# Modulated residual block: gated FFN, pooling plus state-space mixer, gated FFN, norm

A Trainium2 kernel in Tile, and a series of changes to it. Each change is traced through the code, then its result is given.

The kernel keeps the residual stream `x` in SBUF as eight 128-partition slices of 512 tokens and adds to it a gated FFN, a mixer of window pooling and a state-space scan, and a second gated FFN. SP streams weights through `w_raw`; ScalarE and VectorE split each into a rounded part `hi` and a remainder `lo`, and TensorE adds three products per tile into PSUM banks. Modulation rows in `self.mod` and `self.gs` come from `ada_first` for the first norm and from the generator `ada_rest`, which `pump` advances between matmul groups. `big`, `tmp`, the weight tags and the PSUM tags are fixed rings of slots. Tile derives the waits from the order in which the code reads and writes each tile.

## The inputs

The reference program's inputs, by name, type and shape:

~~~text
x: float32 [1, 512, 1024]
c: float32 [1, 1024]
w_ada: float32 [1, 1024, 9216]
b_ada: float32 [1, 9216]
norm_g: float32 [1, 3, 1024]
ffn1_in: float32 [1, 1024, 5632]
ffn1_out: float32 [1, 2816, 1024]
w_in: float32 [1, 1024, 4632]
w_pool: float32 [1, 4, 128, 128]
pool_scale: float32 [1, 512]
conv_w: float32 [1, 4, 2560]
conv_b: float32 [1, 2560]
dt_bias: float32 [1, 24]
a_log: float32 [1, 24]
d_skip: float32 [1, 24]
ssm_norm_g: float32 [1, 1536]
w_out: float32 [1, 2048, 1024]
ffn2_in: float32 [1, 1024, 5632]
ffn2_out: float32 [1, 2816, 1024]
final_g: float32 [1024]
~~~

## The kernel

This version passes the check below.

~~~python
from contextlib import ExitStack
import numpy as np
import concourse.bass as bass
import concourse.tile as tile
from concourse import mybir
F32 = mybir.dt.float32
F32R = mybir.dt.float32r
I32 = mybir.dt.int32
AF = mybir.ActivationFunctionType
ALU = mybir.AluOpType
PSUM = bass.MemoryType.PSUM
P = 128
NT = 512
HT = 256
KD = 8
NPAIR = 22
PORTIONS = ((0, 8), (8, 16), (16, 22))
NHEAD = 24
NG = 4
NCHK = 4
EPS = 1e-5
NSTART = 3
RING = 6
RAW = 3
NBIG = 44
NTMP = 8
FULL = (0, NT)
HALVES = ((0, HT), (HT, NT))
C_C = 0
C_BADA = 8
C_NG = C_BADA + 72
C_FG = C_NG + 24
C_CW = C_FG + 8
C_CB = C_CW + 80
C_PS = C_CB + 20
C_SG = C_PS + 4
C_DS = C_SG + 12
C_DTB = C_DS + 12
C_AL = C_DTB + NHEAD
C_ID = C_AL + NHEAD
NVEC = C_ID + P
K_TRI = 0
K_MASK = 128
K_CNT = 640
K_SEL = 656
NCONST = K_SEL + NHEAD
class Weights:
    def __init__(self, nc, pool, units):
        self.nc, self.pool, self.units = nc, pool, units
        self.tiles = []
        self.used = 0
    def ensure(self, upto):
        nc = self.nc
        while len(self.tiles) < min(upto, len(self.units)):
            _, ap, n = self.units[len(self.tiles)]
            raw = self.pool.tile([P, 1024], F32, name="w_raw", tag="w_raw", bufs=RAW)
            lo = self.pool.tile([P, 1024], F32R, name="w_lo", tag="w_lo", bufs=RING)
            hi = self.pool.tile([P, 1024], F32R, name="w_hi", tag="w_hi", bufs=RING)
            nc.sync.dma_start(out=raw[:, :n], in_=ap)
            nc.scalar.copy(out=hi[:, :n], in_=raw[:, :n])
            nc.vector.tensor_tensor(out=lo[:, :n], in0=raw[:, :n], in1=hi[:, :n].bitcast(F32), op=ALU.subtract)
            self.tiles.append((hi, lo))
    def take(self, keys, ahead=RING):
        i = self.used
        self.ensure(max(i + len(keys), i + ahead))
        for j, key in enumerate(keys):
            assert self.units[i + j][0] == key, (self.units[i + j][0], key)
        self.used = i + len(keys)
        out = self.tiles[i:i + len(keys)]
        for j in range(i, i + len(keys)):
            self.tiles[j] = None
        return out
class Block:
    def __init__(self, ctx, tc, a):
        self.tc, self.nc, self.a = tc, tc.nc, a
        self.sb = ctx.enter_context(tc.tile_pool(name="sb", bufs=1))
        self.ps = ctx.enter_context(tc.tile_pool(name="ps", bufs=1, space=PSUM))
        self.W = Weights(self.nc, self.sb, self.plan())
        self.pending = None
    def big(self, dt=F32):
        return self.sb.tile([P, NT], dt, name="big", tag="big", bufs=NBIG)
    def tmp(self, dt=F32):
        return self.sb.tile([P, NT], dt, name="tmp", tag="tmp", bufs=NTMP)
    def bank(self, tag="mm"):
        return self.ps.tile([P, NT], F32, name="ps_" + tag, tag=tag, bufs={"mm": 4, "t": 2, "y": 2}[tag])
    def plan(self):
        a = self.a
        u = [(("s", k), a["w1s"][k], NSTART * 256) for k in range(KD)]
        def ffn(f, first):
            for pi, (p0, p1) in enumerate(PORTIONS):
                for j in range(max(p0, first), p1):
                    for ab in range(2):
                        u.append((("in", f, j, ab), a["ffn%d_in" % f][2 * j + ab], 1024))
                for m in range(KD):
                    u.append((("out", f, pi, m), a["ffn%d_out" % f][m, :, p0 * P:p1 * P], (p1 - p0) * P))
        def mix(t):
            u.append((("mix", t), a["w_in"][t], 1024))
        ffn(1, NSTART)
        for t in range(4):
            mix(t)
        u.append((("dt",), a["w_dt"], KD * NHEAD))
        for step in self.mixer_steps():
            if step[0] in ("conv", "z"):
                for t in self.mix_tiles(*step):
                    mix(t)
            elif step[0] == "out":
                k0, k1 = step[1], step[2]
                for m in range(KD):
                    u.append((("mo", k0, m), a["w_out"][m, :, k0 * P:k1 * P], (k1 - k0) * P))
        ffn(2, 0)
        return u
    @staticmethod
    def mixer_steps():
        return (("conv", 0), ("z", 0), ("ssd", 0), ("conv", 1), ("z", 1), ("out", 0, 7), ("ssd", 1),
                ("conv", 2), ("z", 2), ("ssd", 2), ("conv", 3), ("z", 3), ("ssd", 3), ("out", 7, 13), ("out", 13, 16))
    @staticmethod
    def mix_tiles(kind, g):
        if kind == "z":
            return [4 + 3 * g + i for i in range(3)]
        return [28 + g, 32 + g] + [16 + 3 * g + i for i in range(3)]
    def mm3(self, ps, w, wc, act, sl, first, last, mcols=P):
        hi, lo = w
        ahi, alo = act
        n = sl[1] - sl[0]
        s = slice(*sl)
        c = slice(wc * mcols, (wc + 1) * mcols)
        o = ps[0:mcols, 0:n]
        T = self.nc.tensor
        T.matmul(o, lhsT=hi[:, c], rhs=ahi[:, s], start=first, stop=False)
        T.matmul(o, lhsT=hi[:, c], rhs=alo[:, s], start=False, stop=False)
        T.matmul(o, lhsT=lo[:, c], rhs=ahi[:, s], start=False, stop=last)
    def split(self, src, hi, lo, sl=FULL):
        s = slice(*sl)
        n = sl[1] - sl[0]
        self.nc.scalar.copy(out=hi[:, s], in_=src[:, :n])
        self.nc.vector.tensor_tensor(out=lo[:, s], in0=src[:, :n], in1=hi[:, s].bitcast(F32), op=ALU.subtract)
    def rstd(self, acc, sl, count, act=False):
        nc, V = self.nc, self.nc.vector
        n = sl[1] - sl[0]
        ps = self.bank("t")
        nc.tensor.matmul(ps[:, :n], lhsT=self.ones, rhs=acc[:, sl[0]:sl[1]], start=True, stop=True)
        v, y, t, u = (self.tmp()[:, :n] for _ in range(4))
        V.tensor_scalar(out=v, in0=ps[:, :n], scalar1=1.0 / count, scalar2=EPS, op0=ALU.mult, op1=ALU.add)
        if act:
            nc.scalar.activation(out=u, in_=ps[:, :n], func=AF.Ln, scale=1.0 / count, bias=self.eps)
            nc.scalar.activation(out=y, in_=u, func=AF.Exp, scale=-0.5)
        else:
            V.tensor_scalar(out=y.bitcast(I32), in0=v.bitcast(I32), scalar1=-0.5, scalar2=float(0x5F3759DF),
                            op0=ALU.mult, op1=ALU.add)
            V.tensor_tensor(out=t, in0=y, in1=y, op=ALU.mult)
            V.tensor_tensor(out=t, in0=t, in1=v, op=ALU.mult)
            V.tensor_scalar(out=u, in0=t, scalar1=0.375, scalar2=-1.25, op0=ALU.mult, op1=ALU.add)
            V.tensor_tensor(out=u, in0=u, in1=t, op=ALU.mult)
            V.scalar_tensor_tensor(out=y, in0=u, scalar=1.875, in1=y, op0=ALU.add, op1=ALU.mult)
        V.tensor_tensor(out=t, in0=y, in1=y, op=ALU.mult)
        V.scalar_tensor_tensor(out=t, in0=t, scalar=-0.5, in1=v, op0=ALU.mult, op1=ALU.mult)
        V.scalar_tensor_tensor(out=y, in0=t, scalar=1.5, in1=y, op0=ALU.add, op1=ALU.mult)
        return y
    def square_into(self, src, sl, acc, first):
        s = slice(*sl)
        if first:
            self.nc.scalar.activation(out=acc[:, s], in_=src, func=AF.Square)
            return
        q = self.tmp()[:, :sl[1] - sl[0]]
        self.nc.scalar.activation(out=q, in_=src, func=AF.Square)
        self.nc.vector.tensor_tensor(out=acc[:, s], in0=acc[:, s], in1=q, op=ALU.add)
    def ada_load(self, k):
        ws = []
        for q in range(4):
            w = self.big()
            self.nc.sync.dma_start(out=w, in_=self.a["ada0"][k, q])
            ws.append(w)
        self.W.ensure(k + 1)
        return ws
    def ada_first(self, k, ws):
        nc = self.nc
        pa = self.bank("t")
        for d in range(KD):
            o = 32 * (d % 4)
            nc.tensor.matmul(pa[o:o + 32, 0:HT], lhsT=self.sc32[:, d, :],
                             rhs=ws[d // 2][:, (d % 2) * HT:(d % 2 + 1) * HT], start=d < 4, stop=d >= 4)
        row = self.tmp()
        nc.scalar.copy(out=row[:, :HT], in_=pa[:, :HT])
        pt = self.bank("t")
        for j in range(2):
            nc.tensor.transpose(out=pt[:, j * P:(j + 1) * P], in_=row[:, j * P:(j + 1) * P], identity=self.ident)
        nc.vector.tensor_reduce(out=self.mod[:, 0:2, k],
                                in_=pt[:, :HT].rearrange("p (j q r) -> p j q r", j=2, r=32)[:, :, :, 0],
                                axis=mybir.AxisListType.X, op=ALU.add)
        nc.vector.tensor_tensor(out=self.mod[:, 0:2, k], in0=self.mod[:, 0:2, k], in1=self.bada[:, 0:2, k], op=ALU.add)
        nc.vector.scalar_tensor_tensor(out=self.gs[:, 0, k:k + 1], in0=self.mod[:, 1, k:k + 1], scalar=1.0,
                                       in1=self.ng[:, 0, k:k + 1], op0=ALU.add, op1=ALU.mult)
    def ada_rest(self):
        nc, V = self.nc, self.nc.vector
        for j in (2, 4, 3, 5, 7, 6, 8):
            row = None
            for h in range(2):
                acc = self.big()
                for q in range(KD):
                    w = self.big()
                    nc.sync.dma_start(out=w, in_=self.a["ada"][j - 2, h, q])
                    s = self.sc[:, q:q + 1]
                    if q == 0:
                        V.tensor_scalar(out=acc, in0=w, scalar1=s, scalar2=None, op0=ALU.mult)
                    else:
                        V.scalar_tensor_tensor(out=acc, in0=w, scalar=s, in1=acc, op0=ALU.mult, op1=ALU.add)
                    if q < KD - 1:
                        yield
                ps = self.bank("t")
                for i in range(4):
                    nc.tensor.matmul(ps[32 * i:32 * (i + 1), 0:P], lhsT=self.ones[:, 0:32],
                                     rhs=acc[:, i * P:(i + 1) * P], start=True, stop=True)
                row = self.tmp()
                nc.scalar.copy(out=row[:, 0:P], in_=ps[:, 0:P])
                for i in range(4):
                    o = 64 * h + 16 * i
                    nc.gpsimd.dma_start(out=self.mod[o:o + 16, j, :],
                                        in_=row[32 * i:32 * i + 1, 0:P].rearrange("o (p k) -> o p k", k=KD))
                if h == 0:
                    yield
            m = self.mod[:, j, :]
            V.tensor_tensor(out=m, in0=m, in1=self.bada[:, j, :], op=ALU.add)
            sub, typ = divmod(j, 3)
            if typ == 1:
                V.scalar_tensor_tensor(out=self.gs[:, sub, :], in0=m, scalar=1.0, in1=self.ng[:, sub, :],
                                       op0=ALU.add, op1=ALU.mult)
            elif typ == 2 and sub != 1:
                V.tensor_scalar(out=m, in0=m, scalar1=0.5, scalar2=None, op0=ALU.mult)
            yield
    def pump(self, n):
        for _ in range(n):
            next(self.bg, None)
    def modulate(self, sub, k, sl, rs, h):
        nc = self.nc
        n = sl[1] - sl[0]
        t = self.tmp()[:, :n]
        nc.vector.tensor_tensor(out=t, in0=self.x[:, k, sl[0]:sl[1]], in1=rs, op=ALU.mult)
        h32 = self.tmp()[:, :n]
        nc.scalar.activation(out=h32, in_=t, func=AF.Identity, scale=self.gs[:, sub, k:k + 1],
                             bias=self.mod[:, 3 * sub, k:k + 1])
        self.split(h32, h[k][0], h[k][1], sl)
    def new_h(self):
        return [(self.big(F32R), self.big(F32R)) for _ in range(KD)]
    def norm_h(self, sub, halves=HALVES):
        h = self.new_h()
        with self.tc.high_priority():
            for sl in halves:
                rs = self.rstd(self.sacc, sl, KD * P)
                for k in range(KD):
                    self.modulate(sub, k, sl, rs, h)
        return h
    def add_out(self, ps, m, sl, gate, stats):
        n = sl[1] - sl[0]
        xs = self.x[:, m, sl[0]:sl[1]]
        self.nc.vector.scalar_tensor_tensor(out=xs, in0=ps[:, :n], scalar=self.mod[:, gate, m:m + 1], in1=xs,
                                            op0=ALU.mult, op1=ALU.add)
        if stats:
            self.square_into(xs, sl, self.sacc, m == 0)
    def out_proj(self, keys, acts, gate, last, late):
        nk = len(acts)
        full = KD - late if last else KD
        for m in range(full):
            (w,) = self.W.take(keys[m:m + 1])
            ps = self.bank()
            for k in range(nk):
                self.mm3(ps, w, k, acts[k], FULL, k == 0, k == nk - 1)
            self.add_out(ps, m, FULL, gate, last)
            self.pump(3)
        if full == KD:
            return
        ws = self.W.take(keys[full:])
        for sl in HALVES:
            for m in range(full, KD):
                ps = self.bank()
                for k in range(nk):
                    self.mm3(ps, ws[m - full], k, acts[k], sl, k == 0, k == nk - 1)
                self.add_out(ps, m, sl, gate, True)
    def glu(self, pa, pb, sl, g):
        nc = self.nc
        n = sl[1] - sl[0]
        sa = self.tmp()[:, :n]
        nc.scalar.activation(out=sa, in_=pa[:, :n], func=AF.Silu)
        g32 = self.tmp()[:, :n]
        nc.vector.tensor_tensor(out=g32, in0=sa, in1=pb[:, :n], op=ALU.mult)
        self.split(g32, g[0], g[1], sl)
    def new_act(self):
        return self.big(F32R), self.big(F32R)
    def pair(self, f, j, h, g):
        wa, wb = self.W.take([("in", f, j, 0), ("in", f, j, 1)])
        pa, pb = self.bank(), self.bank()
        for ps, w in ((pa, wa), (pb, wb)):
            for k in range(KD):
                self.mm3(ps, w, k, h[k], FULL, k == 0, k == KD - 1)
        self.glu(pa, pb, FULL, g)
    def pairs_by_halves(self, f, js, h, gs):
        ws = self.W.take([("in", f, j, ab) for j in js for ab in range(2)])
        for sl in HALVES:
            pss = [self.bank() for _ in ws]
            for k in range(KD):
                for ps, w in zip(pss, ws):
                    self.mm3(ps, w, k, h[k], sl, k == 0, k == KD - 1)
            for i, g in enumerate(gs):
                self.glu(pss[2 * i], pss[2 * i + 1], sl, g)
    def ffn(self, f, h, gate, first, pumps):
        for pi, (p0, p1) in enumerate(PORTIONS):
            gs = {j: self.new_act() for j in range(p0, p1)} if pi else self.g0
            j = p0 if pi else first
            while j < p1:
                if f == 2 and j == 0:
                    self.pairs_by_halves(f, (0, 1), h, (gs[0], gs[1]))
                    j = 2
                    continue
                self.pair(f, j, h, gs[j])
                self.pump(pumps + (pi == 0))
                j += 1
            last = pi == len(PORTIONS) - 1
            self.out_proj([("out", f, pi, m) for m in range(KD)], [gs[j] for j in range(p0, p1)], gate, last, 4)
    def start(self):
        nc, sb, a = self.nc, self.sb, self.a
        V, S = nc.vector, nc.scalar
        vec = sb.tile([P, NVEC], F32, name="vec")
        cst = sb.tile([P, NCONST], F32, name="cst")
        self.wpool = sb.tile([P, NT], F32, name="wpool")
        self.x = sb.tile([P, KD, NT], F32, name="x")
        for k in range(KD):
            nc.sync.dma_start(out=self.x[:, k, :], in_=a["x"][:, k, :])
            if k == 0:
                nc.sync.dma_start(out=vec, in_=a["vec"])
        self.cst = cst
        self.vec = vec
        self.bada = vec[:, C_BADA:C_BADA + 72].rearrange("p (j k) -> p j k", k=KD)
        self.ng = vec[:, C_NG:C_NG + 24].rearrange("p (j k) -> p j k", k=KD)
        self.ident = vec[:, C_ID:C_ID + P]
        self.tri = cst[:, K_TRI:K_TRI + P]
        ones = sb.tile([P, P], F32, name="ones")
        V.memset(ones, 1.0)
        self.ones = ones
        self.eps = sb.tile([P, 1], F32, name="eps")
        V.memset(self.eps, EPS)
        self.sc = sb.tile([P, KD], F32, name="sc")
        S.activation(out=self.sc, in_=vec[:, C_C:C_C + KD], func=AF.Silu)
        self.sc32 = sb.tile([P, KD, 32], F32, name="sc32")
        V.tensor_copy(out=self.sc32, in_=self.sc.broadcast_to([P, KD, 32]))
        self.mod = sb.tile([P, 9, KD], F32, name="mod")
        self.gs = sb.tile([P, 3, KD], F32, name="gs")
        self.sacc = sb.tile([P, NT], F32, name="sacc")
        for k in range(KD):
            self.square_into(self.x[:, k, :], FULL, self.sacc, k == 0)
        rs = self.rstd(self.sacc, FULL, KD * P, act=True)
        h = self.new_h()
        pss = [self.bank() for _ in range(4)] + [self.bank("y") for _ in range(2)]
        loads = [self.ada_load(k) for k in range(2)]
        self.ada_first(0, loads[0])
        self.ada_first(1, loads[1])
        for k in range(KD):
            if k + 2 < KD:
                self.ada_first(k + 2, self.ada_load(k + 2))
            else:
                self.W.ensure(KD + 3 * (k + 3 - KD))
            (w,) = self.W.take([("s", k)], ahead=1)
            self.modulate(0, k, FULL, rs, h)
            for i in range(2 * NSTART):
                self.mm3(pss[i], w, i, h[k], FULL, k == 0, k == KD - 1)
        self.g0 = {j: self.new_act() for j in range(*PORTIONS[0])}
        for j in range(NSTART):
            self.glu(pss[2 * j], pss[2 * j + 1], FULL, self.g0[j])
        nc.sync.dma_start(out=cst, in_=a["cst"])
        nc.sync.dma_start(out=self.wpool, in_=a["w_pool"])
        self.bg = self.ada_rest()
        return h
    def mix_tile(self, t, h):
        (w,) = self.W.take([("mix", t)])
        ps = self.bank()
        for k in range(KD):
            self.mm3(ps, w, k, h[k], FULL, k == 0, k == KD - 1)
        return ps
    def pool_in(self, h):
        nc = self.nc
        ws = self.W.take([("mix", t) for t in range(4)])
        us = [self.big() for _ in range(4)]
        for sl in HALVES:
            pss = [self.bank() for _ in ws]
            for k in range(KD):
                for ps, w in zip(pss, ws):
                    self.mm3(ps, w, k, h[k], sl, k == 0, k == KD - 1)
            for ps, u in zip(pss, us):
                nc.scalar.copy(out=u[:, sl[0]:sl[1]], in_=ps[:, :HT])
        return us
    def pool_mix(self, us, acts):
        nc, V = self.nc, self.nc.vector
        for i, u in enumerate(us):
            win = 2 << i
            s, step = u, 1
            while step < win:
                d = self.tmp()
                V.tensor_tensor(out=d[:, step:], in0=s[:, step:], in1=s[:, :NT - step], op=ALU.add)
                V.tensor_copy(out=d[:, :step], in_=s[:, :step])
                s, step = d, 2 * step
            d = self.tmp()
            e = win - 1
            V.scalar_tensor_tensor(out=d[:, e:], in0=s[:, e:], scalar=1.0 / win, in1=u[:, e:],
                                   op0=ALU.mult, op1=ALU.subtract)
            V.tensor_tensor(out=d[:, :e], in0=s[:, :e], in1=self.cst[:, K_CNT:K_CNT + e], op=ALU.mult)
            V.tensor_tensor(out=d[:, :e], in0=d[:, :e], in1=u[:, :e], op=ALU.subtract)
            ps = self.bank("t")
            nc.tensor.matmul(ps, lhsT=self.wpool[:, i * P:(i + 1) * P], rhs=d, start=True, stop=True)
            m = self.tmp()
            nc.scalar.activation(out=m, in_=ps, func=AF.Identity, scale=self.vec[:, C_PS + i:C_PS + i + 1])
            self.split(m, *acts[i])
    def dt_all(self, h):
        nc, V, S, T = self.nc, self.nc.vector, self.nc.scalar, self.nc.tensor
        sb = self.sb
        (w,) = self.W.take([("dt",)])
        ps = self.bank()
        for k in range(KD):
            self.mm3(ps, w, k, h[k], FULL, k == 0, k == KD - 1, mcols=NHEAD)
        raw = self.tmp()
        S.copy(out=raw[0:NHEAD, :], in_=ps[0:NHEAD, :])
        pt = self.bank("t")
        NC = NCHK * NHEAD
        for c in range(NCHK):
            T.transpose(out=pt[:, c * NHEAD:(c + 1) * NHEAD], in_=raw[0:NHEAD, c * P:(c + 1) * P],
                        identity=self.ident[0:NHEAD, 0:NHEAD])
        def col(name):
            return sb.tile([P, NCHK, NHEAD], F32, name=name)
        def flat(t):
            return t.rearrange("p c h -> p (c h)")
        def rep(ap):
            return ap.rearrange("p (o h) -> p o h", o=1).broadcast_to([P, NCHK, NHEAD])
        ea = sb.tile([P, NHEAD], F32, name="ea")
        S.activation(out=ea, in_=self.vec[:, C_AL:C_AL + NHEAD], func=AF.Exp)
        xb, e, r, s, s2, p = (col("dt%d" % i) for i in range(6))
        V.tensor_tensor(out=xb, in0=pt[:, :NC].rearrange("p (c h) -> p c h", h=NHEAD),
                        in1=rep(self.vec[:, C_DTB:C_DTB + NHEAD]), op=ALU.add)
        V.scalar_tensor_tensor(out=e, in0=xb, scalar=-1.0, in1=xb, op0=ALU.mult, op1=ALU.min)
        S.activation(out=e, in_=e, func=AF.Exp)
        V.tensor_scalar(out=r, in0=e, scalar1=2.0, scalar2=None, op0=ALU.add)
        V.reciprocal(out=r, in_=r)
        V.tensor_tensor(out=s, in0=e, in1=r, op=ALU.mult)
        V.tensor_tensor(out=s2, in0=s, in1=s, op=ALU.mult)
        V.tensor_scalar(out=p, in0=s2, scalar1=1.0 / 15, scalar2=None, op0=ALU.mult)
        for n in (13, 11, 9, 7, 5, 3):
            V.scalar_tensor_tensor(out=p, in0=p, scalar=1.0 / n, in1=s2, op0=ALU.add, op1=ALU.mult)
        V.scalar_tensor_tensor(out=p, in0=p, scalar=1.0, in1=s, op0=ALU.add, op1=ALU.mult)
        V.tensor_scalar(out=xb, in0=xb, scalar1=0.0, scalar2=None, op0=ALU.max)
        self.dt = col("dt")
        V.scalar_tensor_tensor(out=self.dt, in0=p, scalar=2.0, in1=xb, op0=ALU.mult, op1=ALU.add)
        a2 = sb.tile([P, NCHK, 56], F32, name="a2")
        V.memset(a2, 0.0)
        for o in (0, 32):
            V.scalar_tensor_tensor(out=a2[:, :, o:o + NHEAD], in0=self.dt, scalar=-1.0, in1=rep(ea),
                                   op0=ALU.mult, op1=ALU.mult)
        pc = self.bank("t")
        T.matmul(pc[:, 0:NC], lhsT=self.tri, rhs=a2[:, :, 0:NHEAD], start=True, stop=True)
        pe = self.bank("t")
        T.matmul(pe[:, 0:NC], lhsT=self.ones, rhs=a2[:, :, 0:NHEAD], start=True, stop=True)
        self.ncs = col("ncs")
        S.mul(out=flat(self.ncs), in_=pc[:, 0:NC], mul=-1.0)
        self.dst = col("dst")
        V.tensor_tensor(out=flat(self.dst), in0=pe[:, 0:NC], in1=flat(self.ncs), op=ALU.add)
        S.activation(out=self.dst, in_=self.dst, func=AF.Exp)
        self.dec = col("dec")
        S.activation(out=flat(self.dec), in_=pe[:, 0:NC], func=AF.Exp)
        pr = self.bank("t")
        for c in range(NCHK):
            T.matmul(pr[0:56, c * P:(c + 1) * P], lhsT=a2[:, c, :], rhs=self.tri, start=True, stop=True)
        self.csr = sb.tile([56, NT], F32R, name="csr")
        S.copy(out=self.csr, in_=pr[0:56, :])
        V.tensor_tensor(out=self.csr[32:56, :], in0=pr[32:56, :], in1=self.csr[32:56, :].bitcast(F32),
                        op=ALU.subtract)
        self.sel = sb.tile([56, NHEAD], F32R, name="sel")
        S.copy(out=self.sel, in_=self.cst[0:56, K_SEL:K_SEL + NHEAD])
        self.selp = sb.tile([56, NHEAD, 64], F32R, name="selp")
        V.tensor_copy(out=self.selp, in_=self.cst[0:56, K_SEL:K_SEL + NHEAD].broadcast_to([56, NHEAD, 64]))
        self.maskr = sb.tile([P, NT], F32R, name="maskr")
        S.copy(out=self.maskr, in_=self.cst[:, K_MASK:K_MASK + NT])
        self.idr = sb.tile([P, P], F32R, name="idr")
        S.copy(out=self.idr, in_=self.ident)
    def conv(self, g, h):
        nc, V, S = self.nc, self.nc.vector, self.nc.scalar
        outs = []
        for t in self.mix_tiles("conv", g):
            i = t - 16
            ps = self.mix_tile(t, h)
            acc = self.tmp()
            def tap(j):
                return self.vec[:, C_CW + 4 * i + j:C_CW + 4 * i + j + 1]
            S.activation(out=acc, in_=ps, func=AF.Identity, scale=tap(3), bias=self.vec[:, C_CB + i:C_CB + i + 1])
            for s in range(1, 4):
                V.scalar_tensor_tensor(out=acc[:, s:], in0=ps[:, :NT - s], scalar=tap(3 - s), in1=acc[:, s:],
                                       op0=ALU.mult, op1=ALU.add)
            o = self.big()
            S.activation(out=o, in_=acc, func=AF.Silu)
            outs.append(o)
        return outs
    def ssd(self, g, bc, xss, zs, acts):
        nc, V, S, T = self.nc, self.nc.vector, self.nc.scalar, self.nc.tensor
        bt, ct = bc
        def c_(c):
            return slice(c * P, (c + 1) * P)
        pt = self.bank("t")
        for c in range(NCHK):
            T.transpose(out=pt[:, c_(c)], in_=bt[:, c_(c)], identity=self.ident)
        btok = self.big()
        S.copy(out=btok, in_=pt)
        pt = self.bank("t")
        for c in range(NCHK):
            T.matmul(pt[:, c_(c)], lhsT=bt[:, c_(c)], rhs=ct[:, c_(c)], start=True, stop=True)
        sc = self.big()
        S.copy(out=sc, in_=pt)
        ys = []
        acc = self.big()
        for i in range(3):
            h0 = 6 * g + 2 * i
            xs = xss[i]
            def heads(t, c0=0, c1=NCHK):
                return t[:, c0:c1, h0:h0 + 2].broadcast_to([P, c1 - c0, 2, 64])
            def v4(t):
                return t.rearrange("p (c h d) -> p c h d", h=2, d=64)
            pt = self.bank("t")
            for c in range(NCHK):
                T.transpose(out=pt[:, c_(c)], in_=xs[:, c_(c)], identity=self.ident)
            xd = self.big()
            V.tensor_tensor(out=v4(xd), in0=v4(pt), in1=heads(self.dt), op=ALU.mult)
            xe = self.big()
            V.tensor_tensor(out=v4(xe[:, :3 * P]), in0=v4(xd[:, :3 * P]), in1=heads(self.dst, 0, 3), op=ALU.mult)
            pst = self.bank("t")
            for c in range(3):
                T.matmul(pst[:, c_(c)], lhsT=btok[:, c_(c)], rhs=xe[:, c_(c)], start=True, stop=True)
            st = self.big()
            S.copy(out=st[:, c_(0)], in_=pst[:, c_(0)])
            for c in (1, 2):
                V.tensor_tensor(out=v4(st[:, c_(c)]), in0=v4(st[:, c_(c - 1)]), in1=heads(self.dec, c, c + 1),
                                op=ALU.mult)
                V.tensor_tensor(out=st[:, c_(c)], in0=st[:, c_(c)], in1=pst[:, c_(c)], op=ALU.add)
            yd = self.bank("y")
            for r in range(2):
                hd = h0 + r
                pd = self.bank("t")
                T.matmul(pd, lhsT=self.idr, rhs=self.maskr, start=True, stop=False)
                T.matmul(pd, lhsT=self.sel[:, hd:hd + 1].broadcast_to([56, P]), rhs=self.csr, start=False, stop=True)
                e = self.big()
                for c in range(NCHK):
                    S.activation(out=e[:, c_(c)], in_=pd[:, c_(c)], func=AF.Exp, bias=self.ncs[:, c, hd:hd + 1])
                m = self.big()
                V.tensor_tensor(out=m, in0=e, in1=sc, op=ALU.mult)
                for c in range(NCHK):
                    T.matmul(yd[64 * r:64 * (r + 1), c_(c)], lhsT=xd[:, c * P + 64 * r:c * P + 64 * (r + 1)],
                             rhs=m[:, c_(c)], start=True, stop=True)
            yo = self.bank("y")
            for c in range(3):
                T.matmul(yo[:, c_(c)], lhsT=st[:, c_(c)], rhs=ct[:, c_(c + 1)], start=True, stop=True)
            pe = self.bank("t")
            T.matmul(pe[:, :3 * P], lhsT=self.selp[:, h0:h0 + 2, :], rhs=self.csr[:, P:], start=True, stop=True)
            ec = self.tmp()
            S.activation(out=ec[:, :3 * P], in_=pe[:, :3 * P], func=AF.Exp)
            y = self.big()
            q = 3 * g + i
            V.scalar_tensor_tensor(out=y, in0=xs, scalar=self.vec[:, C_DS + q:C_DS + q + 1], in1=yd,
                                   op0=ALU.mult, op1=ALU.add)
            V.tensor_tensor(out=ec[:, :3 * P], in0=ec[:, :3 * P], in1=yo[:, :3 * P], op=ALU.mult)
            V.tensor_tensor(out=y[:, P:], in0=y[:, P:], in1=ec[:, :3 * P], op=ALU.add)
            V.tensor_tensor(out=y, in0=y, in1=zs[i], op=ALU.mult)
            self.square_into(y, FULL, acc, i == 0)
            ys.append(y)
        rs = self.rstd(acc, FULL, 3 * P)
        for i, y in enumerate(ys):
            q = 3 * g + i
            V.scalar_tensor_tensor(out=y, in0=y, scalar=self.vec[:, C_SG + q:C_SG + q + 1], in1=rs,
                                   op0=ALU.mult, op1=ALU.mult)
            self.split(y, *acts[i])
    def mixer(self, h):
        nc, sb = self.nc, self.sb
        us = self.pool_in(h)
        self.dt_all(h)
        acts = {i: self.new_act() for i in range(4)}
        self.pool_mix(us, acts)
        conv, z = {}, {}
        for step in self.mixer_steps():
            kind, g = step[0], step[1]
            if kind == "conv":
                conv[g] = self.conv(g, h)
            elif kind == "z":
                z[g] = []
                for t in self.mix_tiles("z", g):
                    ps = self.mix_tile(t, h)
                    o = self.big()
                    nc.scalar.activation(out=o, in_=ps, func=AF.Silu)
                    z[g].append(o)
                self.pump(2)
            elif kind == "ssd":
                o = [self.new_act() for _ in range(3)]
                for i in range(3):
                    acts[4 + 3 * g + i] = o[i]
                self.ssd(g, conv[g][:2], conv[g][2:], z[g], o)
            else:
                k0, k1 = step[1], step[2]
                last = k1 == 16
                self.out_proj([("mo", k0, m) for m in range(KD)], [acts[k] for k in range(k0, k1)], 5, last, 4)
    def finish(self):
        nc = self.nc
        for sl in HALVES:
            s = slice(*sl)
            rs = self.rstd(self.sacc, sl, KD * P)
            for k in range(KD):
                o = self.x[:, k, s]
                nc.vector.scalar_tensor_tensor(out=o, in0=o, scalar=self.vec[:, C_FG + k:C_FG + k + 1], in1=rs,
                                               op0=ALU.mult, op1=ALU.mult)
                nc.sync.dma_start(out=self.a["out"][:, k, s], in_=o)
    def run(self):
        h = self.start()
        self.ffn(1, h, 2, NSTART, 3)
        self.pump(1000)
        h = self.norm_h(1)
        self.mixer(h)
        h = self.norm_h(2)
        self.g0 = {j: self.new_act() for j in range(*PORTIONS[0])}
        self.ffn(2, h, 8, 0, 0)
        self.finish()
def constants():
    c = np.zeros((P, NCONST), np.float32)
    m, l = np.arange(P)[:, None], np.arange(P)[None, :]
    c[:, K_TRI:K_TRI + P] = m <= l
    c[:, K_MASK:K_MASK + NT] = np.tile(np.where(m <= l, 0.0, -1e30), (1, NCHK))
    c[:, K_CNT:K_CNT + 16] = 1.0 / np.arange(1, 17)
    for h in range(NHEAD):
        c[[h, 32 + h], K_SEL + h] = 1.0
    return c
def arrange(inputs):
    v = {n: np.asarray(a) for n, a in inputs.items()}
    a = {}
    a["x"] = v["x"][0].T.reshape(KD, P, NT).transpose(1, 0, 2)
    def cols(t):
        return t.reshape(-1, P).T
    vec = [cols(v["c"][0]), cols(v["b_ada"][0]), cols(v["norm_g"][0].reshape(-1)), cols(v["final_g"]),
           v["conv_w"][0].reshape(4, 20, P).transpose(2, 1, 0).reshape(P, 80), cols(v["conv_b"][0]),
           cols(v["pool_scale"][0]), cols(v["ssm_norm_g"][0]), cols(np.repeat(v["d_skip"][0], 64)),
           np.tile(v["dt_bias"][0], (P, 1)), np.tile(v["a_log"][0], (P, 1)),
           np.eye(P, dtype=np.float32)]
    a["vec"] = np.concatenate(vec, axis=1)
    assert a["vec"].shape == (P, NVEC)
    a["cst"] = constants()
    wa = v["w_ada"][0].reshape(KD, P, 9, KD, P)
    a["ada0"] = wa[:, :, 0:2].transpose(3, 1, 0, 2, 4).reshape(KD, P, 4, NT).transpose(0, 2, 1, 3)
    a["ada"] = wa[:, :, 2:].transpose(2, 0, 1, 4, 3).reshape(7, KD, P, 2, NT).transpose(0, 3, 1, 2, 4)
    def w_in(t):
        t = t[0].reshape(KD, P, 2, NPAIR, P)
        return t.transpose(3, 2, 1, 0, 4).reshape(2 * NPAIR, P, KD * P)
    def w_out(t):
        return t[0].reshape(-1, P, KD, P).transpose(2, 1, 0, 3).reshape(KD, P, -1)
    a["ffn1_in"] = w_in(v["ffn1_in"])
    a["w1s"] = a["ffn1_in"][:2 * NSTART].reshape(2 * NSTART, P, KD, P).transpose(2, 1, 0, 3).reshape(KD, P, -1)
    a["ffn2_in"] = w_in(v["ffn2_in"])
    a["ffn1_out"] = w_out(v["ffn1_out"])
    a["ffn2_out"] = w_out(v["ffn2_out"])
    a["w_out"] = w_out(v["w_out"])
    wi = v["w_in"][0]
    a["w_in"] = wi[:, :36 * P].reshape(KD, P, 36, P).transpose(2, 1, 0, 3).reshape(36, P, KD * P)
    a["w_dt"] = wi[:, 36 * P:].reshape(KD, P, NHEAD).transpose(1, 0, 2).reshape(P, KD * NHEAD)
    a["w_pool"] = v["w_pool"][0].transpose(1, 0, 2).reshape(P, NT)
    return {n: np.ascontiguousarray(t) for n, t in a.items()}
def kernel(**inputs):
    import concourse.bacc as bacc
    from concourse.bass_utils import run_bass_kernel_spmd
    nc = bacc.Bacc("TRN2", target_bir_lowering=False, num_devices=1)
    arrays, aps = {}, {}
    for name, t in arrange(inputs).items():
        arrays["in_%s_dram" % name] = t
        aps[name] = nc.dram_tensor("in_%s_dram" % name, t.shape, mybir.dt.from_np(t.dtype), kind="ExternalInput").ap()
    aps["out"] = nc.dram_tensor("out_0_dram", (P, KD, NT), F32, kind="ExternalOutput").ap()
    with tile.TileContext(nc) as tc, tc.manual_schedule(engines={mybir.EngineType.SP}), ExitStack() as ctx:
        Block(ctx, tc, aps).run()
    r = run_bass_kernel_spmd(nc, [arrays], core_ids=[0])
    out = r.results[0]["out_0_dram"]
    return np.ascontiguousarray(out.transpose(1, 0, 2).reshape(KD * P, NT).T)[None]
~~~

## The check

Each version is built for the chip and then run in the instruction-level simulator with its race detector on. The run must end, and the outputs must be finite and agree with the reference within bounds. A version can fail by a data race (a PSUM bank conflict among them), a semaphore race, a deadlock, NaN or inf, wrong values, a read of memory that it has not written, or a refusal by the build. The simulator fills memory that was never written with NaN and refuses most reads of bytes that still belong to an earlier tile. Tile gives a tile its slot at its first write; tiles of one tag take their slots in the order in which the code first writes them, while other ready work may be reordered; a deadlock over slots is found when the kernel is built.

## Change 1, to the kernel above

~~~diff
--- before.py
+++ after.py
@@ -207,15 +207,11 @@
                     if q < KD - 1:
                         yield
                 ps = self.bank("t")
-                for i in range(4):
-                    nc.tensor.matmul(ps[32 * i:32 * (i + 1), 0:P], lhsT=self.ones[:, 0:32],
-                                     rhs=acc[:, i * P:(i + 1) * P], start=True, stop=True)
+                nc.tensor.matmul(ps[0:32, :], lhsT=self.ones[:, 0:32], rhs=acc, start=True, stop=True)
                 row = self.tmp()
-                nc.scalar.copy(out=row[:, 0:P], in_=ps[:, 0:P])
-                for i in range(4):
-                    o = 64 * h + 16 * i
-                    nc.gpsimd.dma_start(out=self.mod[o:o + 16, j, :],
-                                        in_=row[32 * i:32 * i + 1, 0:P].rearrange("o (p k) -> o p k", k=KD))
+                nc.scalar.copy(out=row[0:1, :], in_=ps[0:1, :])
+                nc.gpsimd.dma_start(out=self.mod[64 * h:64 * (h + 1), j, :],
+                                    in_=row[0:1, :].rearrange("o (p k) -> o p k", k=KD))
                 if h == 0:
                     yield
             m = self.mod[:, j, :]
@@ -243,11 +239,10 @@
         return [(self.big(F32R), self.big(F32R)) for _ in range(KD)]
     def norm_h(self, sub, halves=HALVES):
         h = self.new_h()
-        with self.tc.high_priority():
-            for sl in halves:
-                rs = self.rstd(self.sacc, sl, KD * P)
-                for k in range(KD):
-                    self.modulate(sub, k, sl, rs, h)
+        for sl in halves:
+            rs = self.rstd(self.sacc, sl, KD * P)
+            for k in range(KD):
+                self.modulate(sub, k, sl, rs, h)
         return h
     def add_out(self, ps, m, sl, gate, stats):
         n = sl[1] - sl[0]
~~~

The change makes `ada_rest` sum `acc` with one 32-row matmul over all 512 columns and move the result to `self.mod` with one 64-partition DMA per half, and it runs `norm_h` without `high_priority`. Two things are to be checked: whether `row[0:1, :]` holds its values in the order in which `self.mod` receives them, and whether `norm_h` can always obtain its `tmp`, `big` and `t` slots.

`rhs=acc` has 512 columns, which fill one PSUM bank in fp32, and `lhsT=self.ones[:, 0:32]` makes each of the 32 output rows equal to the column sums. `ps[0:1, :]` therefore holds every sum once. `arrange` gives `ada` the free index 8p + k, with half `h` covering p from 64h to 64h + 63. The pattern `"o (p k) -> o p k"` with `k=KD` reads element 8p + k of the row as [p, k], and the DMA puts it at partition 64h + p, column k. 64 × 8 = 512 elements leave and arrive in that order.

`norm_h` stands after `self.pump(1000)` or after the mixer, so in code order no earlier `big` or `tmp` tile has a reader left. It needs 16 of 44 `big` slots, at most `v`, `y`, `t`, `u` together, 4 of 8 `tmp` slots, and one of two `t` banks. Each tag is first written in code order, so the first unissued instruction meets only these holders and finds a slot, whatever its priority.

Verdict: it passes the check.

Result: the version passed the check.

## Change 2, to the kernel above

~~~diff
--- before.py
+++ after.py
@@ -141,17 +141,13 @@
         nc.tensor.matmul(ps[:, :n], lhsT=self.ones, rhs=acc[:, sl[0]:sl[1]], start=True, stop=True)
         v, y, t, u = (self.tmp()[:, :n] for _ in range(4))
         V.tensor_scalar(out=v, in0=ps[:, :n], scalar1=1.0 / count, scalar2=EPS, op0=ALU.mult, op1=ALU.add)
-        if act:
-            nc.scalar.activation(out=u, in_=ps[:, :n], func=AF.Ln, scale=1.0 / count, bias=self.eps)
-            nc.scalar.activation(out=y, in_=u, func=AF.Exp, scale=-0.5)
-        else:
-            V.tensor_scalar(out=y.bitcast(I32), in0=v.bitcast(I32), scalar1=-0.5, scalar2=float(0x5F3759DF),
-                            op0=ALU.mult, op1=ALU.add)
-            V.tensor_tensor(out=t, in0=y, in1=y, op=ALU.mult)
-            V.tensor_tensor(out=t, in0=t, in1=v, op=ALU.mult)
-            V.tensor_scalar(out=u, in0=t, scalar1=0.375, scalar2=-1.25, op0=ALU.mult, op1=ALU.add)
-            V.tensor_tensor(out=u, in0=u, in1=t, op=ALU.mult)
-            V.scalar_tensor_tensor(out=y, in0=u, scalar=1.875, in1=y, op0=ALU.add, op1=ALU.mult)
+        V.tensor_scalar(out=y.bitcast(I32), in0=v.bitcast(I32), scalar1=-0.5, scalar2=float(0x5F3759DF),
+                        op0=ALU.mult, op1=ALU.add)
+        V.tensor_tensor(out=t, in0=y, in1=y, op=ALU.mult)
+        V.tensor_tensor(out=t, in0=t, in1=v, op=ALU.mult)
+        V.tensor_scalar(out=u, in0=t, scalar1=0.375, scalar2=-1.25, op0=ALU.mult, op1=ALU.add)
+        V.tensor_tensor(out=u, in0=u, in1=t, op=ALU.mult)
+        V.scalar_tensor_tensor(out=y, in0=u, scalar=1.875, in1=y, op0=ALU.add, op1=ALU.mult)
         V.tensor_tensor(out=t, in0=y, in1=y, op=ALU.mult)
         V.scalar_tensor_tensor(out=t, in0=t, scalar=-0.5, in1=v, op0=ALU.mult, op1=ALU.mult)
         V.scalar_tensor_tensor(out=y, in0=t, scalar=1.5, in1=y, op0=ALU.add, op1=ALU.mult)
@@ -164,21 +160,17 @@
         q = self.tmp()[:, :sl[1] - sl[0]]
         self.nc.scalar.activation(out=q, in_=src, func=AF.Square)
         self.nc.vector.tensor_tensor(out=acc[:, s], in0=acc[:, s], in1=q, op=ALU.add)
-    def ada_load(self, k):
-        ws = []
+    def ada_first(self, k):
+        nc = self.nc
+        pa = self.bank("t")
         for q in range(4):
             w = self.big()
-            self.nc.sync.dma_start(out=w, in_=self.a["ada0"][k, q])
-            ws.append(w)
-        self.W.ensure(k + 1)
-        return ws
-    def ada_first(self, k, ws):
-        nc = self.nc
-        pa = self.bank("t")
-        for d in range(KD):
-            o = 32 * (d % 4)
-            nc.tensor.matmul(pa[o:o + 32, 0:HT], lhsT=self.sc32[:, d, :],
-                             rhs=ws[d // 2][:, (d % 2) * HT:(d % 2 + 1) * HT], start=d < 4, stop=d >= 4)
+            nc.sync.dma_start(out=w, in_=self.a["ada0"][k, q])
+            for r in range(2):
+                d = 2 * q + r
+                o = 32 * (d % 4)
+                nc.tensor.matmul(pa[o:o + 32, 0:HT], lhsT=self.sc32[:, d, :], rhs=w[:, r * HT:(r + 1) * HT],
+                                 start=d < 4, stop=d >= 4)
         row = self.tmp()
         nc.scalar.copy(out=row[:, :HT], in_=pa[:, :HT])
         pt = self.bank("t")
@@ -319,13 +311,12 @@
         nc, sb, a = self.nc, self.sb, self.a
         V, S = nc.vector, nc.scalar
         vec = sb.tile([P, NVEC], F32, name="vec")
+        nc.sync.dma_start(out=vec, in_=a["vec"])
         cst = sb.tile([P, NCONST], F32, name="cst")
-        self.wpool = sb.tile([P, NT], F32, name="wpool")
         self.x = sb.tile([P, KD, NT], F32, name="x")
         for k in range(KD):
             nc.sync.dma_start(out=self.x[:, k, :], in_=a["x"][:, k, :])
-            if k == 0:
-                nc.sync.dma_start(out=vec, in_=a["vec"])
+        nc.gpsimd.dma_start(out=cst, in_=a["cst"])
         self.cst = cst
         self.vec = vec
         self.bada = vec[:, C_BADA:C_BADA + 72].rearrange("p (j k) -> p j k", k=KD)
@@ -346,17 +337,11 @@
         self.sacc = sb.tile([P, NT], F32, name="sacc")
         for k in range(KD):
             self.square_into(self.x[:, k, :], FULL, self.sacc, k == 0)
-        rs = self.rstd(self.sacc, FULL, KD * P, act=True)
+        rs = self.rstd(self.sacc, FULL, KD * P)
         h = self.new_h()
         pss = [self.bank() for _ in range(4)] + [self.bank("y") for _ in range(2)]
-        loads = [self.ada_load(k) for k in range(2)]
-        self.ada_first(0, loads[0])
-        self.ada_first(1, loads[1])
         for k in range(KD):
-            if k + 2 < KD:
-                self.ada_first(k + 2, self.ada_load(k + 2))
-            else:
-                self.W.ensure(KD + 3 * (k + 3 - KD))
+            self.ada_first(k)
             (w,) = self.W.take([("s", k)], ahead=1)
             self.modulate(0, k, FULL, rs, h)
             for i in range(2 * NSTART):
@@ -364,8 +349,6 @@
         self.g0 = {j: self.new_act() for j in range(*PORTIONS[0])}
         for j in range(NSTART):
             self.glu(pss[2 * j], pss[2 * j + 1], FULL, self.g0[j])
-        nc.sync.dma_start(out=cst, in_=a["cst"])
-        nc.sync.dma_start(out=self.wpool, in_=a["w_pool"])
         self.bg = self.ada_rest()
         return h
     def mix_tile(self, t, h):
@@ -571,6 +554,8 @@
             self.split(y, *acts[i])
     def mixer(self, h):
         nc, sb = self.nc, self.sb
+        self.wpool = sb.tile([P, NT], F32, name="wpool")
+        nc.gpsimd.dma_start(out=self.wpool, in_=self.a["w_pool"])
         us = self.pool_in(h)
         self.dt_all(h)
         acts = {i: self.new_act() for i in range(4)}
@@ -609,7 +594,7 @@
                 nc.sync.dma_start(out=self.a["out"][:, k, s], in_=o)
     def run(self):
         h = self.start()
-        self.ffn(1, h, 2, NSTART, 3)
+        self.ffn(1, h, 2, NSTART, 4)
         self.pump(1000)
         h = self.norm_h(1)
         self.mixer(h)
~~~

The change uses the integer-seeded `rstd` everywhere, loads `ada0` tiles inside `ada_first`, drops the early `W.ensure` calls, moves the `vec`, `cst` and `wpool` loads, and raises `pumps` to 4. Two things are to be checked: whether the SP loads, kept in code order, can always obtain their `big` and `w_raw` slots, and whether the first norm's `rstd` stays accurate enough.

In pass `k`, `ada_first` writes one `w` at a time, read only by the two matmuls behind it, and `modulate` adds two `h` tiles: at most 16 `big` slots live in code order, 15 while a `w` is live. Later 16 `h` tiles, 16 activations, `acc` and one `w` make 34 of 44. A raw tile is read only by the copy and the subtract of its own `ensure` pass, one of three slots; a `take` keeps at most six of six `w_hi`. Tags fill in code order and SP follows it, so the first unissued load finds a slot. Five pairs pump 25 steps, against 16 for `self.mod[:, 2, :]`.

The seed uses integer operands, which the Trainium skill's "VectorE: DVE Perf Modes" says are converted to fp32, exact only below 2^24. Bits near 2^30 lose under 2^8 units, or 3e-5, beside the seed's own 3.5 per cent. With δ = 1 − y²v within 0.071, the quadratic leaves (5/16)δ³, 1.1e-4, and the closing Newton step leaves 1.5e², 2e-8. That is below fp32 rounding.

Verdict: it passes the check.

Result: the version passed the check.

## Change 3, on top of change 2

~~~diff
--- before.py
+++ after.py
@@ -37,12 +37,12 @@
 C_DS = C_SG + 12
 C_DTB = C_DS + 12
 C_AL = C_DTB + NHEAD
-C_ID = C_AL + NHEAD
-NVEC = C_ID + P
-K_TRI = 0
-K_MASK = 128
-K_CNT = 640
-K_SEL = 656
+NVEC = C_AL + NHEAD
+K_ID = 0
+K_TRI = 128
+K_MASK = 256
+K_CNT = 768
+K_SEL = 784
 NCONST = K_SEL + NHEAD
 class Weights:
     def __init__(self, nc, pool, units):
@@ -134,7 +134,7 @@
         n = sl[1] - sl[0]
         self.nc.scalar.copy(out=hi[:, s], in_=src[:, :n])
         self.nc.vector.tensor_tensor(out=lo[:, s], in0=src[:, :n], in1=hi[:, s].bitcast(F32), op=ALU.subtract)
-    def rstd(self, acc, sl, count, act=False):
+    def rstd(self, acc, sl, count):
         nc, V = self.nc, self.nc.vector
         n = sl[1] - sl[0]
         ps = self.bank("t")
@@ -257,7 +257,7 @@
             for k in range(nk):
                 self.mm3(ps, w, k, acts[k], FULL, k == 0, k == nk - 1)
             self.add_out(ps, m, FULL, gate, last)
-            self.pump(3)
+            self.pump(1)
         if full == KD:
             return
         ws = self.W.take(keys[full:])
@@ -303,7 +303,7 @@
                     j = 2
                     continue
                 self.pair(f, j, h, gs[j])
-                self.pump(pumps + (pi == 0))
+                self.pump(pumps)
                 j += 1
             last = pi == len(PORTIONS) - 1
             self.out_proj([("out", f, pi, m) for m in range(KD)], [gs[j] for j in range(p0, p1)], gate, last, 4)
@@ -321,13 +321,11 @@
         self.vec = vec
         self.bada = vec[:, C_BADA:C_BADA + 72].rearrange("p (j k) -> p j k", k=KD)
         self.ng = vec[:, C_NG:C_NG + 24].rearrange("p (j k) -> p j k", k=KD)
-        self.ident = vec[:, C_ID:C_ID + P]
+        self.ident = cst[:, K_ID:K_ID + P]
         self.tri = cst[:, K_TRI:K_TRI + P]
         ones = sb.tile([P, P], F32, name="ones")
         V.memset(ones, 1.0)
         self.ones = ones
-        self.eps = sb.tile([P, 1], F32, name="eps")
-        V.memset(self.eps, EPS)
         self.sc = sb.tile([P, KD], F32, name="sc")
         S.activation(out=self.sc, in_=vec[:, C_C:C_C + KD], func=AF.Silu)
         self.sc32 = sb.tile([P, KD, 32], F32, name="sc32")
@@ -604,6 +602,7 @@
         self.finish()
 def constants():
     c = np.zeros((P, NCONST), np.float32)
+    c[:, K_ID:K_ID + P] = np.eye(P)
     m, l = np.arange(P)[:, None], np.arange(P)[None, :]
     c[:, K_TRI:K_TRI + P] = m <= l
     c[:, K_MASK:K_MASK + NT] = np.tile(np.where(m <= l, 0.0, -1e30), (1, NCHK))
@@ -620,8 +619,7 @@
     vec = [cols(v["c"][0]), cols(v["b_ada"][0]), cols(v["norm_g"][0].reshape(-1)), cols(v["final_g"]),
            v["conv_w"][0].reshape(4, 20, P).transpose(2, 1, 0).reshape(P, 80), cols(v["conv_b"][0]),
            cols(v["pool_scale"][0]), cols(v["ssm_norm_g"][0]), cols(np.repeat(v["d_skip"][0], 64)),
-           np.tile(v["dt_bias"][0], (P, 1)), np.tile(v["a_log"][0], (P, 1)),
-           np.eye(P, dtype=np.float32)]
+           np.tile(v["dt_bias"][0], (P, 1)), np.tile(v["a_log"][0], (P, 1))]
     a["vec"] = np.concatenate(vec, axis=1)
     assert a["vec"].shape == (P, NVEC)
     a["cst"] = constants()
@@ -653,7 +651,7 @@
         arrays["in_%s_dram" % name] = t
         aps[name] = nc.dram_tensor("in_%s_dram" % name, t.shape, mybir.dt.from_np(t.dtype), kind="ExternalInput").ap()
     aps["out"] = nc.dram_tensor("out_0_dram", (P, KD, NT), F32, kind="ExternalOutput").ap()
-    with tile.TileContext(nc) as tc, tc.manual_schedule(engines={mybir.EngineType.SP}), ExitStack() as ctx:
+    with tile.TileContext(nc) as tc, ExitStack() as ctx:
         Block(ctx, tc, aps).run()
     r = run_bass_kernel_spmd(nc, [arrays], core_ids=[0])
     out = r.results[0]["out_0_dram"]
~~~

The change moves the identity from `vec` to `cst`, removes `self.eps` and the `act` argument, lowers the pump counts, and drops `manual_schedule` for SP. Two things are to be checked: whether `ada_rest` is pumped far enough to write `self.mod[:, 2, :]` before the first `out_proj` reads it, and whether the new `K_` offsets agree between `constants` and every slice of `cst`.

One `j` of `ada_rest` takes 7 + 1 + 7 + 1 = 16 calls of `next`, and `j = 2` comes first. Before the first `out_proj`, pairs 3 to 7 each pump 4, which makes 20 calls. Both halves, the bias add and the 0.5 scaling of `self.mod[:, 2, :]` are traced before `add_out` reads it. The portions end at 28, 68 and 96 calls, and `self.pump(1000)` traces the other 16 of 112 before `norm_h(1)`.

In `cst` the identity takes columns 0–127, the triangle 128–255, the mask 256–767, the counts 768–783 and the selectors 784–807, so `NCONST` is 808. `constants` and every slice use the same names, and the longest count slice has 15 columns. `vec` now sums to 288 columns, equal to `NVEC`. The `cst` load stands before the transposes of `ada_first`, so Tile orders them.

No line reads `self.eps` or passes `act`. Without `manual_schedule`, each tag is still first written in code order, and a `take` holds at most six weights in six slots.

Verdict: it passes the check.

Result: the version passed the check.

## Change 4, to the kernel above

~~~diff
--- before.py
+++ after.py
@@ -311,7 +311,7 @@
                     j = 2
                     continue
                 self.pair(f, j, h, gs[j])
-                self.pump(pumps + (pi == 0))
+                self.pump(pumps)
                 j += 1
             last = pi == len(PORTIONS) - 1
             self.out_proj([("out", f, pi, m) for m in range(KD)], [gs[j] for j in range(p0, p1)], gate, last, 4)
~~~

The change makes `ffn` pump `ada_rest` by `pumps` after each pair in every portion, without the extra step in the first portion. Two things are to be checked: whether the steps pumped before the first `out_proj` complete the write of `self.mod[:, 2, :]` that `add_out` reads, and whether the later rows of `self.mod` and `self.gs` are written before `norm_h(1)` reads them.

`ada_rest` yields after `q` = 0 to 6 in each half, once more after half `h == 0`, and once after the tail of each `j`. One `j` costs 7 + 1 + 7 + 1 = 16 calls of `next`, and `j = 2` is first. Portion 0 of `ffn(1, ...)` runs pairs 3 to 7, each followed by `self.pump(pumps)` with 3, which makes 15 calls. The fifteenth stops after `q = 6` of half `h = 1`. The last product, the DMAs into partitions 64 to 127 of `self.mod[:, 2, :]` and the bias add lie behind that yield.

`out_proj` then calls `add_out` for `m = 0` with gate 2, ahead of its own `self.pump(3)`. Of `self.mod`, `start` writes only `self.mod[:, 0:2, k]`, and no memset covers the tile. Tile orders a read behind writes that stand earlier in code, and these stand later. `scalar=self.mod[:, gate, m:m + 1]` therefore reads 64 partitions that nothing has written.

The later rows are in order: by `self.pump(1000)` all 112 steps are finished, before `norm_h(1)`. The first gate read comes long before that.

Verdict: it reads memory that it has not written, or goes out of bounds.

Result: the version read memory that it had not written, or went out of bounds.

~~~text
RuntimeError: Attempt to read data for sbuf tensor mod_84 (id: 14) accessed memory that's partially uninitialized
~~~

## Change 5, on top of change 3

~~~diff
--- before.py
+++ after.py
@@ -58,6 +58,7 @@
             hi = self.pool.tile([P, 1024], F32R, name="w_hi", tag="w_hi", bufs=RING)
             nc.sync.dma_start(out=raw[:, :n], in_=ap)
             nc.scalar.copy(out=hi[:, :n], in_=raw[:, :n])
+            lo = raw.bitcast(F32R)
             nc.vector.tensor_tensor(out=lo[:, :n], in0=raw[:, :n], in1=hi[:, :n].bitcast(F32), op=ALU.subtract)
             self.tiles.append((hi, lo))
     def take(self, keys, ahead=RING):
@@ -199,15 +200,11 @@
                     if q < KD - 1:
                         yield
                 ps = self.bank("t")
-                for i in range(4):
-                    nc.tensor.matmul(ps[32 * i:32 * (i + 1), 0:P], lhsT=self.ones[:, 0:32],
-                                     rhs=acc[:, i * P:(i + 1) * P], start=True, stop=True)
+                nc.tensor.matmul(ps[0:32, :], lhsT=self.ones[:, 0:32], rhs=acc, start=True, stop=True)
                 row = self.tmp()
-                nc.scalar.copy(out=row[:, 0:P], in_=ps[:, 0:P])
-                for i in range(4):
-                    o = 64 * h + 16 * i
-                    nc.gpsimd.dma_start(out=self.mod[o:o + 16, j, :],
-                                        in_=row[32 * i:32 * i + 1, 0:P].rearrange("o (p k) -> o p k", k=KD))
+                nc.scalar.copy(out=row[0:1, :], in_=ps[0:1, :])
+                nc.gpsimd.dma_start(out=self.mod[64 * h:64 * (h + 1), j, :],
+                                    in_=row[0:1, :].rearrange("o (p k) -> o p k", k=KD))
                 if h == 0:
                     yield
             m = self.mod[:, j, :]
@@ -235,11 +232,10 @@
         return [(self.big(F32R), self.big(F32R)) for _ in range(KD)]
     def norm_h(self, sub, halves=HALVES):
         h = self.new_h()
-        with self.tc.high_priority():
-            for sl in halves:
-                rs = self.rstd(self.sacc, sl, KD * P)
-                for k in range(KD):
-                    self.modulate(sub, k, sl, rs, h)
+        for sl in halves:
+            rs = self.rstd(self.sacc, sl, KD * P)
+            for k in range(KD):
+                self.modulate(sub, k, sl, rs, h)
         return h
     def add_out(self, ps, m, sl, gate, stats):
         n = sl[1] - sl[0]
~~~

The change writes each weight's low part in place over `raw`, sums `acc` in `ada_rest` with one matmul and one DMA per half, and drops `high_priority` from `norm_h`. Two things are to be checked: whether the `RAW` slots of `w_raw` cover the weights that `pairs_by_halves`, `pool_in` and `out_proj` hold together, and whether `row[0:1, :]` matches the order of `self.mod`.

`lo = raw.bitcast(F32R)` makes the low part the raw tile itself, so a `w_raw` slot stays held until the last matmul that reads `lo`. `RAW` is 3. Earlier takes hold one or two weights. The last `out_proj` of `ffn(1, ...)` has `full` = 4, and `ws = self.W.take(keys[full:])` gives four weights, each read in both passes of `for sl in HALVES:`.

The weights for `m` = 4, 5 and 6 hold the three slots, and the load for `m = 7` waits for one. A slot is released only after that weight's second-half matmuls, which write a new `mm` bank. `mm` banks are first written in code order, so that bank must follow the first-half bank of `m = 7`. The first write there reads `hi` of weight 7, copied from the raw tile that is still waiting. The circle closes. `pool_in` and `pairs_by_halves` also hold four weights over two halves, but they come later, in `mixer` and under `f == 2`.

`row[0:1, :]` sends element 8p + k to partition 64h + p, column k, which is the order of `ada`. The build stops on `w_raw`.

Verdict: it deadlocks.

Result: the version deadlocked.

~~~text
DeadlockException: Deadlock detected!
Tile w_raw_2892 (needed by I-2895, InstDMACopy from kernel.py::59) is waiting for a slot of tag 'w_raw' (without tag= or offset=, a tile's tag is its name) of pool 'sb' (bufs=3); all of that tag's slots are held by w_raw_2824, w_raw_2830, w_raw_2860.
If the tiles on a line above must be live at the same time, raise bufs= for their tag or give some of them another tag.
  line 650, in kernel: with tile.TileContext(nc) as tc, ExitStack() as ctx:
~~~
